# A change to a kernel

A Trainium2 kernel in raw Bass. Each change is traced through the code before it is run; then its result is given, and at the end why.

## The inputs

From the reference program:

~~~python
D_MODEL = 1024
BATCH = 1
SEQ = 1024
DEPTH = 1
GRID_W = 64
CTX_LEN = 256
HEAD_DIM = 64
ATTN_WIDTH = D_MODEL // 2
N_Q_HEADS = ATTN_WIDTH // HEAD_DIM
N_KV_HEADS = N_Q_HEADS // 4
Q_PER_KV = N_Q_HEADS // N_KV_HEADS
KV_WIDTH = N_KV_HEADS * HEAD_DIM
WINDOW = 128
BLOCK = 128
ROPE_BASE = 10000.0
RWKV_WIDTH = D_MODEL // 2
RWKV_HEAD_DIM = 64
RWKV_HEADS = RWKV_WIDTH // RWKV_HEAD_DIM
DECAY_LORA = 32
ICLR_LORA = 32
GATE_LORA = 96
RWKV_IN_WIDTH = 3 * RWKV_WIDTH + DECAY_LORA + ICLR_LORA + GATE_LORA
SHORT_CONV = 3
N_BRANCHES = 2
IN_WIDTH = ATTN_WIDTH + 2 * KV_WIDTH + RWKV_IN_WIDTH + N_BRANCHES * D_MODEL
D_FF = 4 * D_MODEL
N_MOD = 6
NORM_EPS = 1e-6
LNX_EPS = 1e-5 * RWKV_HEAD_DIM
IN_SPLITS = [ATTN_WIDTH, ATTN_WIDTH + KV_WIDTH, ATTN_WIDTH + 2 * KV_WIDTH,
             ATTN_WIDTH + 2 * KV_WIDTH + RWKV_IN_WIDTH]
DEPTH_2 = 2
SGU_HEADS = 4
SGU_HEAD_DIM = 64
SGU_W = SGU_HEADS * SGU_HEAD_DIM
CHUNK = 128
FNET_GROUPS = 4
FNET_GROUP_DIM = 64
V_DIM = 128
def setup_inputs(seed=0):
    out = dict(first_inputs(seed))
    for name, value in second_inputs(seed + 1).items():
        if name != "x":
            out[name + "_2"] = value
    return out
def setup_inputs(seed=0):
    import zlib
    import numpy as np
    out = dict(_drawn_inputs(seed))
    spreads = {}
    factors = {'ctx': 4.329,
     'norm1_g': 3.337,
     'sink': 64.0,
     'decay_w0': 3.139,
     'decay_w2': 3.361,
     'k_k': 8.0,
     'k_a': 2.74,
     'lnx_w': 8.0,
     'lnx_b': 8.0,
     'ctx_2': 7.539,
     'c_ctx_2': 3.0,
     'b_ada_2': 4.355,
     'sgu_norm_2': 8.0,
     'b_sgu_2': 8.0,
     'q_lora_norm_2': 8.0,
     'kv_lora_norm_2': 8.0,
     'q_norm_2': 8.0,
     'k_norm_2': 8.0}
    for name, (base, spread) in spreads.items():
        noise = np.random.default_rng([zlib.crc32(name.encode()), seed]).standard_normal(out[name].shape)
        drawn = base * np.exp(spread * noise) if base else spread * noise
        out[name] = jnp.asarray(drawn.astype(out[name].dtype))
    for name, factor in factors.items():
        out[name] = (out[name] * factor).astype(out[name].dtype)
    return out
~~~

## The kernel

This version passes the check below. Parts that the changes do not touch are left out, as marked.

~~~python
from contextlib import ExitStack
import numpy as np
import concourse.bass as bass
from concourse import mybir
F32 = mybir.dt.float32
I32 = mybir.dt.int32
U32 = mybir.dt.uint32
F32R = mybir.dt.float32r
ALU = mybir.AluOpType
ACT = mybir.ActivationFunctionType
AX = mybir.AxisListType
P = 128
D = 1024
KT = D // P
L = 1024
C = 256
T = L + C
# ... lines 18 to 26 left out
    def __init__(self, nc, name):
        self.nc, self.name, self.sems, self.stack = nc, name, [], ExitStack()
# ... lines 29 to 31 left out
    def sb(self, name, shape, dt=F32, side="left"):
        return self.stack.enter_context(self.nc.sbuf_tensor(f"{self.name}_{name}", shape, dt, side=side))
    def ps(self, name, shape, dt=F32):
        return self.stack.enter_context(self.nc.psum_tensor(f"{self.name}_{name}", shape, dt))
    def sem(self, name):
        self.sems.append(self.nc.alloc_semaphore(name=f"{self.name}_{name}"))
        return self.sems[-1]
    def slots(self, name, n=2):
        return [self.sem(f"{name}{b}") for b in range(n)]
# ... lines 41 to 46 left out
    def __init__(self, eng, sem, i=None, per=0):
        self.eng, self.sem, self.i, self.per, self.n = eng, sem, i, per, 0
# ... lines 49 to 58 left out
        self.nc, self.stack = nc, ExitStack()
# ... lines 60 to 64 left out
    def load(self, eng, *sources):
        self.parts, c = len(sources), 0
        for x in sources:
            eng.dma_start(self.raw[:, :, c:c + x.shape[2]], x).then_inc(self.full, 16)
            c += x.shape[2]
# ... lines 70 to 77 left out
class SplitWeights:
    def __init__(self, nc, s, kt, ps_full, uses, ahead=None):
# ... lines 80 to 90 left out
    def load(self, sp, b, ordinal, source):
        sp.wait_ge(self.split_done[b], ordinal)
        sp.dma_start(self.raw[b], source).then_inc(self.full[b], 16)
# ... lines 94 to 109 left out
    def multiply(self, pe, b, ordinal, rhs, kt, spans, ps, rows=P, ready=None):
# ... lines 111 to 130 left out
class Modulation:
    W = 512
    BLOCK = 4 * W
    ALL = 6 * D // BLOCK
    def __init__(self, nc, s, ident, conds, w_ada, b_ada, mod, banks, ring=None, part=(0, ALL)):
        self.first, self.BLOCKS = part[0], part[1] - part[0]
        self.LOADS = self.BLOCKS * KT
        self.nc, self.ident, self.conds, self.w_ada, self.b_ada = nc, ident, conds, w_ada, b_ada
        self.mod, self.banks = mod, banks
        self.cond_rows, self.silu_sb = s.sb("cond", [2 * KT, P]), s.sb("silu_sb", [P, KT, 32])
        if ring is None:
            room = s.sb("w_ada", [P, 6, self.BLOCK])
            ring = [room[:, e] for e in range(6)]
        self.w, self.ring = ring, len(ring)
# ... lines 145 to 149 left out
    def load_small(self, eng):
# ... lines 151 to 160 left out
    def load(self, eng):
        for e in range(self.LOADS):
            b, k = self.first + e // KT, e % KT
            if e >= self.ring:
                eng.wait_ge(self.w_used[e % self.ring], e // self.ring)
            eng.dma_start(self.w[e % self.ring], self.w_ada[k * P:(k + 1) * P, b * self.BLOCK:(b + 1) * self.BLOCK]
                          ).then_inc(self.w_full[e % self.ring], 16)
    def pad(self, dve):
        self.nc.vector.memset(self.silu_sb[:], 0.0).then_inc(self.padded, 1)
        self.nc.vector.memset(self.rows[:], 0.0).then_inc(self.padded, 1)
    def turn_conds(self, pe):
        pe.wait_ge(self.cond_loaded, 32)
        self.nc.tensor.transpose(self.banks[0][:, 0:2 * KT], self.cond_rows[:], self.ident[0:2 * KT, 0:2 * KT]
                                 ).then_inc(self.cond_turned, 1)
    def silu(self, act):
        act.wait_ge(self.cond_turned, 1)
        act.wait_ge(self.padded, 1)
        self.nc.scalar.activation(self.silu_sb[:, :, 0:2], self.banks[0][:, 0:2 * KT].rearrange("p (j k) -> p k j", j=2),
                                  ACT.Silu).then_inc(self.silu_done, 1)
    def multiply(self, pe, e):
# ... lines 181 to 183 left out
        pe.wait_ge(self.w_full[e % self.ring], 16 * (e // self.ring + 1))
# ... lines 185 to 188 left out
        mm.then_inc(self.w_used[e % self.ring], 1)
    def read_out(self, dve, b):
        e = b * KT + KT - 1
        dve.wait_ge(self.bias_loaded, 128)
        dve.wait_ge(self.w_used[e % self.ring], e // self.ring + 1)
        self.nc.vector.tensor_tensor(self.rows[:, b], self.banks[b], self.rows[:, b], ALU.add).then_inc(self.read, 1)
    def turn(self, pe, b):
        pe.wait_ge(self.read, b + 1)
        for c in range(4):
            tr = self.nc.tensor.transpose(self.banks[b][:, c * P:(c + 1) * P], self.rows[:, b, c * P:(c + 1) * P],
                                          self.ident)
        tr.then_inc(self.turned, 1)
    def put_out(self, dve, b):
        dve.wait_ge(self.turned, b + 1)
        return self.nc.vector.tensor_copy(
            self.mod[:, 16 * (self.first + b):16 * (self.first + b) + 16].rearrange("p (q c) j -> p q c j", c=4),
            self.banks[b].rearrange("p (c q m) -> p q c m", q=4, m=32)[:, :, :, 0:2])
def first_norm(nc, name, ident, x, ctx, g_vec, conds, w_ada, b_ada, mod, h, room, y):
    TT = T // P
    tiles = [(k, t0, n) for t0, n in CHUNKS for k in range(KT)]
    NU = len(tiles)
    RING = 6
    with Stage(nc, name) as s:
        rows = room[:, 0:TT * D].rearrange("p (t d) -> p t d", t=TT)
        ring = [room[:, (TT + 2 * e) * D:(TT + 2 * e + 2) * D] for e in range(2)] + [
            y[:, 2 * e * D:(2 * e + 2) * D] for e in range(2)]
        more = s.sb("ring", [P, RING - len(ring), 2 * D])
        ring += [more[:, e] for e in range(RING - len(ring))]
# ... lines 217 to 224 stand in the diff
        gained, turned, whole_done, hi_done = s.sem("gained"), s.sem("turned"), s.sem("whole"), s.sem("hi")
        lo_done = s.slots("lo")
        biased, g_turned, g_read = s.sem("biased"), s.sem("g_turned"), s.sem("g_read")
# ... lines 228 to 234 left out
        with nc.Block() as block:
            @block.sync
            def _(sp):
                sp.dma_start(g_rows[:], g_vec.rearrange("(k p) -> k p", p=P)).then_inc(g_loaded, 16)
# ... lines 239 to 243 left out
            def _(pool):
                m.load_small(pool)
                for u in own[1]:
                    lo(pool, 1, u)
            @block.scalar
            def _(act):
# ... lines 250 to 257 left out
                for u, (k, t0, n) in enumerate(tiles):
                    act.wait_ge(whole_done, u + 1)
                    nc.scalar.activation(h[0][:, k, t0:t0 + n], whole[:, u % 4, 0:n], ACT.Copy).then_inc(hi_done, 1)
            @block.tensor
            def _(pe):
                def turn(u):
# ... lines 264 to 266 left out
                    for i in range(n // P):
                        t = t0 // P + i
                        mm = nc.tensor.matmul(ph[:, u % 5, i * P:(i + 1) * P], rows[:, t, k * P:(k + 1) * P],
                                              diag[:, t], start=True, stop=True)
# ... lines 271 to 297 stand in the diff
                nc.vector.reciprocal(rs[:], rs[:]).then_inc(inv_done, 1)
                dve.wait_ge(inv_done, 1)
                for t in range(TT):
# ... lines 301 to 303 left out
                m.put_out(dve, 0).then_inc(biased, 1)
                dve.wait_ge(g_read, 1)
# ... lines 306 to 310 left out
                for u, (k, t0, n) in enumerate(tiles):
# ... lines 312 to 316 left out
                    nc.vector.tensor_scalar(whole[:, u % 4, 0:n], ph[:, u % 5, 0:n], gain[:, j, k:k + 1],
                                            mod[:, k:k + 1, j], ALU.mult, ALU.add).then_inc(whole_done, 1)
                    if u and u - 1 in own[0]:
# ... lines 320 to 328 stand in the diff
        self.nc, self.ones, self.ident, self.groups, self.g_vec, self.ss, self.bc = (nc, ones, ident, groups, g_vec,
                                                                                     ss, bc)
        self.spans = [(n, c0, min(512, gr[2] - c0)) for n, gr in enumerate(groups) for c0 in range(0, gr[2], 512)]
        self.first_tile = [sum(w for _, _, w in self.spans[:m]) // P for m in range(len(self.spans))]
        self.TT = sum(w for _, _, w in self.spans) // P
# ... lines 334 to 349 left out
    def load(self, sp):
        if self.g_vec is not None:
            with self.nc.allow_non_contiguous_dma("a vector into columns"):
                sp.dma_start(self.g[:], self.g_vec.rearrange("(k p) -> p k", p=P)).then_inc(self.g_loaded, 16)
# ... lines 354 to 476 left out
        self.nc, self.ident, self.acc, self.gates, self.norm, self.banks = nc, ident, acc, gates, norm, banks
# ... lines 478 to 481 left out
    def load(self, sp):
        for t in range(T // P):
            if t >= 8:
                sp.wait_ge(self.turned, KT)
            sp.dma_start(self.rows[t % 8], self.acc[t * P:(t + 1) * P, :]).then_inc(self.loaded[t], 16)
# ... lines 487 to 517 left out
        ss, bc, pc = s.ps("ss", [P, 512]), s.ps("bc", [P, 2, 512]), s.ps("pc", [P, C // P, KT, P])
        norm = Norm(nc, s, ones, ident, [(xT, 0, L, xT, None, None)], g_vec, ss, bc)
        side = beside(s, [s.ps("side", [P, 512])[:]])
# ... lines 521 to 523 left out
            def _(sp):
                norm.load(sp)
                for t in range(C // P):
                    sp.dma_start(rows[:, t], ctx[t * P:(t + 1) * P, :]).then_inc(row_loaded[t], 16)
            @block.gpsimd
            def _(pool):
                side.load_small(pool)
                side.load(pool)
# ... lines 532 to 567 left out
    TT = L // P
# ... lines 569 to 571 left out
        pg, ps = s.ps("pg", [P, D]), s.ps("ps", [P, 3, D])
# ... lines 573 to 602 left out
            def _(act):
                act.wait_ge(spread, 1)
                nc.scalar.activation(gate_row[:], pg[:], ACT.Copy).then_inc(gate_ready, 1)
            @block.gpsimd
            def _(pool):
                pool.wait_ge(gate_ready, 1)
                for t in range(1, TT, 2):
                    weigh(pool, 1, t)
# ... lines 611 to 626 left out
            def _(sp):
                sp.dma_start(dst[:], dram).then_inc(loaded, 16)
                sp.wait_ge(loaded, 16)
# ... lines 630 to 635 left out
        part = s.sb("part", [P, 2, 512])
        ps = s.ps("ps", [P, 3, 512])
# ... lines 638 to 661 left out
            def _(pool):
                for m in range(2, NT):
                    w.split(pool, m % 2, m // 2, full=32 * (m // 2 + 1) if m < 4 else 80)
# ... lines 665 to 721 left out
        ps = s.ps("ps", [P, 2, 2, 512])
# ... lines 723 to 726 left out
            def _(sp):
                with sp.Fori(0, NT // 2) as i:
                    for b in range(2):
                        w.load(sp, b, i, by_tiles(w_gl)[:, :, bass.ds(i * (2 * P) + b * P, P)])
                ahead.load(sp, *sources)
            @block.gpsimd
            def _(pool):
                with pool.Fori(1, NT // 2) as i:
                    for b in range(2):
                        w.split(pool, b, i)
                ahead.split(pool)
            @block.tensor
            def _(pe):
                with pe.Fori(0, NT // 2) as i:
                    for b in range(2):
                        pe.wait_ge(ps_free[b], i)
                        w.multiply(pe, b, i, h, KT, LAT, ps[:, b])
            @block.vector
            def _(dve):
                for b in range(2):
                    w.first_low(dve, b)
# ... lines 748 to 766 left out
        ps = s.ps("ps", [P, 2, 3, 512])
        cw_loaded, zeroed, tail_conv = s.sem("cw"), s.sem("zeroed"), s.sem("tail")
# ... lines 769 to 790 left out
            def _(pool):
                with pool.Fori(1, 7) as i:
                    for b in range(2):
                        w.split(pool, b, i)
# ... lines 795 to 849 left out
def window_attention(nc, name, cst, ident, qT, kT, v, sink, yT, ahead, source):
# ... lines 851 to 865 left out
    with Stage(nc, name) as s:
# ... lines 867 to 878 left out
        side_done = s.sem("side")
        o_done, turned_out, y_copied, chain_sem = s.sem("o"), s.sem("turned_out"), s.sem("y_copied"), s.sem("chain")
        with nc.Block() as block:
            @block.sync
            def _(sp):
                sp.dma_start(window[:], cst["window"][:, 1]).then_inc(loaded, 16)
                sp.dma_start(sk[:], sink.partition_broadcast(P)).then_inc(loaded, 16)
                ahead.load(sp, source)
            @block.gpsimd
            def _(pool):
                ahead.split(pool)
# ... lines 890 to 982 left out
            def _(dve):
# ... lines 984 to 1032 left out
                for u in range(len(STEPS)):
# ... lines 1034 to 1036 left out
                    if u and u % 4 == 0:
                        copy_out(u // 4 - 1)
                    if u + 2 < len(STEPS):
# ... lines 1040 to 1046 stand in the diff
    with Stage(nc, name) as s:
        kvec, g2 = s.sb("kvec", [P, 4]), s.sb("g2", [96, 512])
# ... lines 1049 to 1055 stand in the diff
                                                        s.sem("spread"), s.sem("keys"))
        g_ready, g_done, g_copied = s.sem("g_ready"), s.sem("g_done"), s.sem("g_copied")
        g_stored = s.slots("g_stored")
        with nc.Block() as block:
            @block.sync
            def _(sp):
# ... lines 1062 to 1077 stand in the diff
                        act.wait_ge(summed, q - 2)
                    nc.scalar.activation(sq[:, q % 3, 0:n], kk[:, m, t0:t0 + n], ACT.Square).then_inc(squared, 1)
                act.wait_ge(clamped, 1)
                nc.scalar.activation(rs[:], rs[:], ACT.Sqrt).then_inc(rooted, 1)
                for m in range(4):
# ... lines 1083 to 1099 stand in the diff
                    for c in range(n // P):
# ... lines 1101 to 1110 stand in the diff
                        pe.wait_ge(keys_done, q - 2)
                    for c in range(n // P):
                        for j in range(2):
                            mm = nc.tensor.matmul(bc[64 * j:64 * j + 64, q % 3, c * P:(c + 1) * P],
# ... lines 1115 to 1134 stand in the diff
                nc.vector.reciprocal(rs[:], rs[:]).then_inc(inv_done, 1)
                for q, (m, t0, n) in enumerate(units):
# ... lines 1137 to 1142 stand in the diff
        self.names, self.since = [x for x in names if x not in late], since
    def at(self, i, *name, ahead=0):
        return self.before(i + ahead) + (self.names if i + ahead < self.since else self.late).index(name) + 1
# ... lines 1146 to 1148 left out
RCH = 64
HALF_E = 0.5 * float(np.exp(-0.5))
def recurrence(nc, name, eye, masks, reset, lora_w, ka, rkv, kk, lora_in, S, y, w):
# ... lines 1152 to 1166 left out
    with Stage(nc, name) as s:
        banks = [s.ps(f"ps{d}", [P, 4, 512]) for d in dirs]
# ... lines 1169 to 1171 left out
        dve_chain, passed = s.slots("dve_chain"), s.sem("passed")
# ... lines 1173 to 1188 left out
        with nc.Block() as block:
            @block.tensor
            def _(pe):
                def lora(i, ahead, q):
# ... lines 1193 to 1204 left out
                def turn(i, final):
# ... lines 1206 to 1352 left out
            def _(dve):
# ... lines 1354 to 1382 left out
                def turn(i, final):
# ... lines 1384 to 1414 left out
                    for c in cs:
                        for d in dirs:
# ... lines 1417 to 1428 left out
                            nc.vector.tensor_tensor(S[:, d], S[:, d], end, ALU.mult).then_inc(dve_done[d], 1)
# ... lines 1430 to 1433 left out
            def _(pool):
                def gates(i, ahead, d):
# ... lines 1436 to 1444 left out
                    nc.gpsimd.tensor_tensor(kn, kn, rkv[:, 4:8, t], ALU.mult).then_inc(pool_ahead[d], 1)
# ... lines 1446 to 1449 left out
                def turn(i, final):
# ... lines 1451 to 1455 left out
                    for d in dirs:
                        nc.gpsimd.tensor_copy(w[d]["v"], rkv[:, 8:12, bass.ds(tokens(i, d), P)]).then_inc(pool_done[d], 1)
                    for lv in range(LEVELS):
                        for d in dirs:
# ... lines 1460 to 1466 left out
                            nc.gpsimd.tensor_tensor(b["lv"][:, lv % 2], b["ab"][:, :, 0],
                                                    masks[:, d, lv].unsqueeze(1).to_broadcast([P, 8, RCH]), ALU.mult
                                                    ).then_inc(pool_done[d], 1)
# ... lines 1470 to 1483 stand in the diff
                lwa=[2, 4, P], e=[2, 4, P], en=[4, P], end=[4, 2], kr=[4, 2, 2, RCH], bn=[2, 4, P], v=[4, P],
# ... lines 1485 to 1529 stand in the diff
    LNX_EPS = 1e-5 * 64
    NU = len(units)
    with Stage(nc, name) as s:
        vec_rows, vec = s.sb("vec_rows", [16, P]), s.sb("vec", [P, 6, 4])
        lora_w = s.sb("lora_w", [65, 2, 512])
# ... lines 1535 to 1538 left out
        pm, pb, pa = s.ps("pm", [P, 512]), s.ps("pb", [P, 512]), s.ps("pa", [P, 2, 512])
        ss = s.ps("ss", [P, 4 * NU, 2])
        vec_loaded, loaded, zeroed, g_loaded, vec_done = (s.sem("vec_loaded"), s.sem("loaded"), s.sem("zeroed"),
                                                          s.slots("g_loaded", 4), s.sem("vec"))
# ... lines 1543 to 1552 left out
        side = beside(s, [px[:, b] for b in range(3)])
        bc = [pm[:], pb[:], pa[:, 0], pa[:, 1]]
# ... lines 1555 to 1558 left out
        with nc.Block() as block:
            @block.gpsimd
            def _(pool):
                nc.gpsimd.memset(lora_w[:], 0.0).then_inc(zeroed, 1)
# ... lines 1563 to 1576 left out
            def _(sp):
                for j, v in enumerate((k_a, r_k.rearrange("h k -> (h k)"), lnx_w, lnx_b)):
                    sp.dma_start(vec_rows[4 * j:4 * j + 4], v.rearrange("(k p) -> k p", p=P)).then_inc(vec_loaded, 16)
                sp.dma_start(ones64[:], cst["ones64"]).then_inc(loaded, 16)
                sp.wait_ge(zeroed, 1)
                for d in range(2):
                    sp.dma_start(lora_w[32:64, d], iclr_a2[d]).then_inc(loaded, 16)
                    sp.dma_start(lora_w[64:65, d], iclr_a0[d:d + 1]).then_inc(loaded, 16)
                def part(dram, q):
# ... lines 1586 to 1588 left out
                for q in range(4):
                    sp.dma_start(g[:, q], part(g_dram, q)).then_inc(g_loaded[q], 16)
                ya.load(sp)
                for q in range(4, NU):
                    sp.wait_ge(done, q - 3)
                    sp.dma_start(g[:, q % 4], part(g_dram, q)).then_inc(g_loaded[q % 4], 16)
# ... lines 1595 to 1715 left out
        ps = s.ps("ps", [P, 2, len(spans), 512])
# ... lines 1717 to 1721 left out
            def _(sp):
                w.load(sp, 1, 0, source(1))
                with sp.Fori(1, tiles // 2) as i:
                    for b in range(2):
                        w.load(sp, b, i, source(i * 2 + b))
            @block.gpsimd
            def _(pool):
                with pool.Fori(1, tiles // 2) as i:
                    for b in range(2):
                        w.split(pool, b, i)
# ... lines 1732 to 1765 left out
        for x, gate, t0, n in parts:
# ... lines 1767 to 1771 left out
class BranchAhead:
    def __init__(self, nc, name, dram, mats):
        self.stack, self.dram, self.mats = ExitStack(), dram, mats
        self.room = self.stack.enter_context(nc.sbuf_tensor(name, [P, 4, L], F32, side=RIGHT))
        self.w = self.stack.enter_context(nc.sbuf_tensor(name + "_w", [P, 2, 4, P], F32, side=RIGHT))
        self.loaded = nc.alloc_semaphore(name=name + "_loaded")
    def load(self, sp):
        sp.dma_start(self.room[:], by_tiles(self.dram)).then_inc(self.loaded, 16)
        for j in range(2):
            sp.dma_start(self.w[:, j], by_tiles(self.mats[j])[:, :, 0:P]).then_inc(self.loaded, 16)
# ... lines 1782 to 1788 left out
        part = s.sb("part", [P, 2, L])
        rows = s.sb("rows", [P, 4, D])
        ps = s.ps("ps", [P, 2, 4, 512])
# ... lines 1792 to 1893 left out
        ps = s.ps("ps", [P, 2, 2, 512])
        ss, bc = s.ps("ss", [P, 512]), s.ps("bc", [P, 2, 512])
# ... lines 1896 to 1921 left out
            def _(pool):
                tiles(pool, lambda b, q, i: w.split(pool, b, up_no(q, i)),
                      lambda b, q, i: w.split(pool, b, down_no(q, i)))
# ... lines 1925 to 2003 left out
        ss = s.sb("ss", [P, rows])
        groups = [(*gr[:3], h, *gr[4:]) for gr in groups]
        bank = s.ps("bank", [P, 8, 512])
        ps, pv = bank[:, 0:6].rearrange("p (a c) t -> p a c t", a=2), bank[:, 6:8]
# ... lines 2008 to 2039 left out
            def _(pool):
                for m in range(len(TILES) + 2):
                    w.split(pool, m % 2, m // 2, full=16 * (m // 2 + 1) + (16 if m in (7, 9) else 0))
# ... lines 2043 to 2141 left out
        self.nc, self.ones, self.ident, self.parts, self.rs, self.sq, self.ss = nc, ones, ident, parts, rs, sq, ss
        self.units = [(i, t0, n) for i, (_, _, _, _, spans) in enumerate(parts) for t0, n in spans]
        self.first = [sum(n for _, _, n in self.units[:u]) // P for u in range(len(self.units))]
        TT = sum(n for _, _, n in self.units) // P
# ... lines 2146 to 2170 left out
        for i, (_, _, width, _, _) in enumerate(self.parts):
# ... lines 2172 to 2180 left out
    def enter(self, s, bc):
        self.bc, self.g = bc, s.sb("norm_g", [P, len(self.parts), 2])
        self.loaded, self.spread, self.done = s.sem("norm_loaded"), s.sem("norm_spread"), s.sem("norm_done")
    def load(self, sp):
        with self.nc.allow_non_contiguous_dma("a vector into columns"):
            for i, (_, tiles, _, vec, _) in enumerate(self.parts):
                sp.dma_start(self.g[:, i, 0:tiles], vec.rearrange("(k p) -> p k", p=P)).then_inc(self.loaded, 16)
    def spreads(self, pe):
        for u, (_, _, n) in enumerate(self.units):
# ... lines 2190 to 2208 left out
        self.nc, self.ident, self.uT, self.vn, self.mixT, self.pT, self.pz = nc, ident, uT, vn, mixT, pT, pz
# ... lines 2210 to 2224 left out
    def turn(self, pe):
        pe.wait_ge(self.loaded, 96)
        for h in range(4):
            tr = self.nc.tensor.transpose(self.pT[:, h * P:(h + 1) * P], self.wr[:, h], self.ident)
        tr.then_inc(self.turned, 1)
# ... lines 2230 to 2255 left out
        self.nc, self.cst, self.fT, self.mixT, self.sines = nc, cst, fT, mixT, sines
        self.pz, self.pm, self.py, self.pmid = pz, pm, py, pmid
# ... lines 2258 to 2281 left out
        for q, (t0, n, h, _) in enumerate(self.HT):
# ... lines 2283 to 2287 left out
        for q, (t0, n, h, _) in enumerate(self.HT):
# ... lines 2289 to 2304 left out
        for q, (_, _, h, _) in enumerate(self.HT):
# ... lines 2306 to 2313 left out
        for q, (_, _, h, _) in enumerate(self.HT):
# ... lines 2315 to 2340 left out
        for q, (_, _, h, _) in enumerate(self.HT):
# ... lines 2342 to 2345 left out
        py, sines = self.py, self.sines
        for q, (t0, n, h, _) in enumerate(self.HT):
# ... lines 2348 to 2358 left out
        gate = TokenGate(nc, s, ident, *gate_of, bank[:, 3], bank[:, 4:6])
# ... lines 2360 to 2362 left out
            def _(sp):
                norms.load(sp)
                gate.load(sp)
                four.load(sp)
                load_ahead(sp)
# ... lines 2368 to 2377 left out
            def _(act):
                gate.copy(act)
                four.keep(act)
                four.keep_sines(act)
            @block.vector
            def _(dve):
                norms.scale(dve)
                four.fold_even(dve)
                gate.apply(dve)
                four.write(dve)
            @block.gpsimd
            def _(pool):
                four.fold_odd(pool)
# ... lines 2391 to 2400 left out
    columns = [0] + [sum(x[2] for x in units[:e]) // P for e in part_end]
# ... lines 2402 to 2413 left out
        raw, side = s.sb("raw", [P, 2, W]), s.sb("side", [P, 2, W])
# ... lines 2415 to 2421 left out
        ss = [bank[:, 6 + j, 0:2 * (columns[j + 1] - columns[j])].rearrange("p (c h) -> p c h", h=2) for j in range(2)]
# ... lines 2423 to 2426 left out
                                                       s.sem("side"), s.sem("rope_out"))
# ... lines 2428 to 2633 left out
def attend(nc, name, ident, q_nope, q_rope, k_nope, k_rope, v, q0, blocks, k0, mixT, ahead=None, source=None):
# ... lines 2635 to 2642 left out
    with Stage(nc, name) as s:
# ... lines 2644 to 2653 left out
        with nc.Block() as block:
            @block.sync
            def _(sp):
                if ahead is not None:
                    ahead.load(sp, source)
            @block.gpsimd
            def _(pool):
                if ahead is not None:
                    ahead.split(pool)
# ... lines 2663 to 2719 left out
            def _(act):
                for u in range(len(PAIRS)):
# ... lines 2722 to 2725 left out
                    for j in heads:
                        if nt > SPLIT:
# ... lines 2728 to 2730 left out
                            nc.scalar.activation(probT[:, j, SPLIT:nt], pS[:, j, SPLIT * P:NK].rearrange(
                                "p (k t) -> p k t", t=P), ACT.Copy).then_inc(copied_a[j], 1)
# ... lines 2733 to 2776 left out
def col(mod, n, j=0):
    return mod[:, n * KT:(n + 1) * KT, j]
def first_mixers(nc, cst, ident, ones, a, scratch, mod, next_mod, branches):
    w_in = a["w_in"][0]
    c_rw = WQ + 2 * WKV
    def sb(stack, name, shape, dt=F32):
        return stack.enter_context(nc.sbuf_tensor(name, shape, dt))
    y = branches.enter_context(nc.sbuf_tensor("y", [P, 4, L], F32, side=RIGHT))
    with ExitStack() as recur:
        lora_in = sb(recur, "lora_in", [65, T])
        rkv = sb(recur, "rkv", [P, 12, T])
        with ExitStack() as with_h:
            lora_a, lora_b = flat(y[:])[:, 0:T], flat(y[:])[0:32, T:2 * T]
# ... lines 2790 to 2797 left out
            project_qkv(nc, "qkv", cst, ident, h, w_in, qT, kT, v, flat(y[:]), ahead)
            ahead = WeightsAhead(nc, "rkv_first", KT)
            window_attention(nc, "window", cst, ident, qT, kT, v, a["sink"][0], y, ahead, cols[:, :, c_rw:c_rw + P])
            project_rwkv(nc, "rkv", h, w_in[:, c_rw:c_rw + WRW], a["conv_w"][0], rkv, lora_a, lora_b, ahead, y[:],
# ... lines 2802 to 2811 stand in the diff
                           lambda *args: Modulation(nc, args[0], ident, (a["c_2"][0], a["c_ctx_2"]), a["w_ada_2"][0],
                                                    a["b_ada_2"][0], next_mod, *args[1:]))
    return y, ya
def first_rest(nc, ident, ones, a, scratch, mod, xT, y, ya, branches):
    def sb(stack, name, shape, dt=F32):
        return stack.enter_context(nc.sbuf_tensor(name, shape, dt))
# ... lines 2818 to 2833 left out
def choose_tokens(nc, name, ones, ident, norm_groups, w_router, groups, idx, gain, quarter_idx, h_dram, acc_dram,
                  load_ahead, beside=None):
# ... lines 2836 to 2843 left out
    with Stage(nc, name) as s:
# ... lines 2845 to 2854 left out
        ps = s.ps("ps", [P, 2, KT, P])
        norm = Norm(nc, s, ones, ident, norm_groups, None, ps[:, 0, 0:4].rearrange("p k t -> p (k t)"),
                    pT[:].rearrange("p (b t) -> p b t", b=3))
        row_turned, row_copied, row_stored = s.sem("row_turned"), s.sem("row_copied"), s.slots("row_stored")
        zero_set, zero_stored = s.sem("zero_set"), s.sem("zero_stored")
        side = None if beside is None else beside(s, [pT[:, b * 512:(b + 1) * 512] for b in range(3)])
# ... lines 2861 to 2886 left out
            def _(pool):
                nc.gpsimd.memset(zero[:], 0.0).then_inc(zero_set, 1)
                if side is not None:
                    side.load_small(pool)
                    side.load(pool)
# ... lines 2892 to 3027 left out
class ExpertWeights:
    PIECES = KT // 2
    def __init__(self, nc, name, w_gate, w_up):
        self.stack, self.mats = ExitStack(), (w_gate, w_up)
        self.room = self.stack.enter_context(nc.sbuf_tensor(name + "_room", [P, self.PIECES, 2, 1024], F32, side=RIGHT))
        self.full = [nc.alloc_semaphore(name=f"{name}_full{c}") for c in range(self.PIECES)]
# ... lines 3034 to 3036 left out
    def load(self, sp, e, c):
        for j, w in enumerate(self.mats):
            sp.dma_start(self.room[:, c, :, j * FE:(j + 1) * FE],
                         w[e].rearrange("(k p) f -> p k f", p=P)[:, 2 * c:2 * c + 2]).then_inc(self.full[c], 16)
# ... lines 3041 to 3325 left out
    def sb(stack, name, shape, dt=F32, side="left"):
        return stack.enter_context(nc.sbuf_tensor(nm + name, shape, dt, side=side))
# ... lines 3328 to 3383 left out
    scratch = {name: nc.dram_tensor("s_" + name, shape, F32, kind="Internal").ap()
               for name, shape in (("gates", (2 * D, L)), ("g", (512, L)), ("ya", (512, L)),
                                   ("h", (T, D)), ("acc", (T, D)))}
    with ExitStack() as stack:
        def sb(name, shape):
            return stack.enter_context(nc.sbuf_tensor(name, shape, F32))
        ident, ones = sb("ident", [P, P]), sb("ones", [P, P])
        mod, mods = sb("mod", [P, 6 * KT, 2]), [sb("mod2_0", [P, 6 * KT, 2])]
# ... lines 3392 to 3435 left out
    masks = np.zeros((2, 8, 64, 64), f)
    for lv in range(6):
        b = 1 << lv
        masks[0, lv] = (i // b % 2 == 1) & (j // b == i // b - 1)
    masks[0, 6], masks[0, 7] = j < i, j <= i
    masks[1] = masks[0].transpose(0, 2, 1)
# ... lines 3442 to 3462 left out
    arrays, a, cst = {}, {}, {}
# ... lines 3464 to 3474 left out
~~~

## The check

Each version is built for the chip and then run in the instruction-level simulator with its race detector on. The run must end, and the outputs must be finite and agree with the reference within bounds. A version can fail by a data race, a semaphore race, a deadlock, NaN or inf, wrong values, a read of memory that it has not written, or a refusal by the build. The simulator fills memory that was never written with NaN and refuses most reads of bytes that still belong to an earlier tile.

## Change 1, to the kernel above

~~~diff
--- before.py
+++ after.py
@@ -217,8 +217,8 @@
         g_rows, g, gain = s.sb("g_rows", [KT, P]), s.sb("g", [P, KT]), s.sb("gain", [P, 2, KT])
         sq, rs, diag = s.sb("sq", [P, D]), s.sb("rs", [P, TT]), s.sb("diag", [P, TT, P])
         whole = s.sb("whole", [P, 4, 512])
-        pm, ph = s.ps("pm", [P, 3, 512]), s.ps("ph", [P, 5, 512])
-        m = Modulation(nc, s, ident, conds, w_ada, b_ada, mod, [pm[:, b] for b in range(3)], ring)
+        pm, ph = s.ps("pm", [P, 2, 512]), s.ps("ph", [P, 5, 512])
+        m = Modulation(nc, s, ident, conds, w_ada, b_ada, mod, [pm[:, 0]], ring, part=(0, 1))
         g_loaded, row_loaded = s.sem("g"), s.slots("row", TT)
         squared, mean_done, rooted, inv_done, diag_done = (s.sem("squared"), s.sem("mean"), s.sem("rooted"),
                                                            s.sem("inv"), s.sem("diag"))
@@ -271,27 +271,19 @@
                     mm.then_inc(turned, 1)
                 m.turn_conds(pe)
                 pe.wait_ge(g_loaded, 16)
-                nc.tensor.transpose(pm[:, 2, 0:KT], g_rows[:], ident[0:KT, 0:KT]).then_inc(g_turned, 1)
+                nc.tensor.transpose(pm[:, 1, 0:KT], g_rows[:], ident[0:KT, 0:KT]).then_inc(g_turned, 1)
                 for e in range(KT):
                     m.multiply(pe, e)
                 m.turn(pe, 0)
                 pe.wait_ge(diag_done, 1)
                 pe.wait_ge(g_read, 1)
-                e = KT
                 for u in range(NU):
                     turn(u)
-                    if u >= 5 and u % 2:
-                        m.multiply(pe, e)
-                        e += 1
-                for e in range(e, m.LOADS):
-                    m.multiply(pe, e)
-                for b in range(1, m.BLOCKS):
-                    m.turn(pe, b)
             @block.vector
             def _(dve):
                 m.pad(dve)
                 dve.wait_ge(g_turned, 1)
-                nc.vector.tensor_copy(g[:], pm[:, 2, 0:KT]).then_inc(g_read, 1)
+                nc.vector.tensor_copy(g[:], pm[:, 1, 0:KT]).then_inc(g_read, 1)
                 dve.wait_ge(squared, TT)
                 nc.vector.tensor_scalar(rs[:], rs[:], 1.0 / D, EPS, ALU.mult, ALU.add).then_inc(mean_done, 1)
                 dve.wait_ge(rooted, 1)
@@ -320,9 +312,6 @@
                         lo(dve, 0, u - 1)
                 if NU - 1 in own[0]:
                     lo(dve, 0, NU - 1)
-                for b in range(1, m.BLOCKS):
-                    m.read_out(dve, b)
-                    m.put_out(dve, b)
 class Norm:
     PAIRS = KT // 2
     def __init__(self, nc, s, ones, ident, groups, g_vec, ss, bc, work=None):
@@ -1040,7 +1029,52 @@
                         maxima(u + 2)
                 outputs(len(STEPS) - 1)
                 copy_out(NB - 1)
-def prepare_recurrence(nc, name, cst, ident, rkv, lora_a, lora_b, k_k, gate_g2, kk, lora_in, g_dram):
+class RecurrenceConstants:
+    def __init__(self, nc, name, stack):
+        def sb(x, shape, dt=F32):
+            return stack.enter_context(nc.sbuf_tensor(f"{name}_{x}", shape, dt))
+        self.nc = nc
+        self.masks = sb("masks", [P, 2, 8, RCH], mybir.dt.bfloat16)
+        self.eye = sb("eye", [P, RCH])
+        self.reset = sb("reset", [P, 512], mybir.dt.bfloat16)
+        self.lora_w = sb("lora_w", [65, 2, 2, 512])
+        self.ka = sb("ka", [P, 2, 4])
+        self.S = sb("S", [P, 2, 4, RCH])
+    def enter(self, s):
+        self.masks32 = s.sb("masks32", [P, 2, 8, RCH])
+        self.ka_loaded, self.lora_loaded, self.mask_loaded = s.sem("ka"), s.sem("lora"), s.sem("mask")
+        self.zeroed, self.started, self.eye_loaded = s.sem("zeroed"), s.sem("started"), s.sem("eye")
+    def start(self, pool):
+        self.nc.gpsimd.memset(self.lora_w[:], 0.0).then_inc(self.started, 1)
+    def load(self, sp, cst, decay_w0, decay_w2, iclr_a0, iclr_a2, k_a):
+        with self.nc.allow_non_contiguous_dma("a vector into columns"):
+            sp.dma_start(self.ka[:, 0], k_a.rearrange("(k p) -> p k", p=P)).then_inc(self.ka_loaded, 16)
+        sp.dma_start(self.masks32[:], cst["masks"]).then_inc(self.mask_loaded, 16)
+        for h in range(2):
+            sp.dma_start(self.eye[64 * h:64 * h + 64], cst["ident"][0:64, 0:64]).then_inc(self.eye_loaded, 16)
+        sp.wait_ge(self.started, 1)
+        for d in range(2):
+            sp.dma_start(self.lora_w[0:32, d, 0], decay_w2[d]).then_inc(self.lora_loaded, 16)
+            sp.dma_start(self.lora_w[32:64, d, 1], iclr_a2[d]).then_inc(self.lora_loaded, 16)
+            sp.dma_start(self.lora_w[64:65, d, 0], decay_w0[d:d + 1]).then_inc(self.lora_loaded, 16)
+            sp.dma_start(self.lora_w[64:65, d, 1], iclr_a0[d:d + 1]).then_inc(self.lora_loaded, 16)
+    def landed(self, sp):
+        sp.wait_ge(self.lora_loaded, 128)
+        sp.wait_ge(self.eye_loaded, 32)
+    def reset_states(self, dve):
+        nc = self.nc
+        nc.vector.memset(self.reset[:], 1.0).then_inc(self.zeroed, 1)
+        nc.vector.memset(self.S[:], 0.0)
+        dve.wait_ge(self.zeroed, 1)
+        nc.vector.memset(self.reset[:].rearrange("p (a t) -> p a t", t=RCH)[:, :, 0:1], 0.0)
+    def derive(self, dve):
+        nc = self.nc
+        dve.wait_ge(self.ka_loaded, 16)
+        nc.vector.tensor_scalar(self.ka[:, 1], self.ka[:, 0], -1.0, 1.0, ALU.mult, ALU.add)
+        dve.wait_ge(self.mask_loaded, 16)
+        nc.vector.tensor_copy(self.masks[:], self.masks32[:])
+def prepare_recurrence(nc, name, cst, ident, rkv, lora_a, lora_b, k_k, gate_g2, kk, lora_in, g_dram, consts, vectors,
+                       beside, y):
     units = [(m, t0, n) for m in range(4) for t0, n in CHUNKS]
     TT = T // P
     first = [m * TT + t0 // P for m, t0, _ in units]
@@ -1049,7 +1083,11 @@
         pick = s.sb("pick", [P, 2])
         sq, rs = s.sb("sq", [P, 3, 512]), s.sb("rs", [P, 4 * TT, 2])
         hg, gout = s.sb("hg", [96, L]), s.sb("gout", [P, 2, L])
-        ss, bc, pg = s.ps("ss", [P, 4 * TT, 2]), s.ps("bc", [P, 3, 512]), s.ps("pg", [P, 2, 2, 512])
+        ss, bc, pg = s.ps("ss", [P, 4 * TT, 2]), s.ps("bc", [P, 3, 512]), s.ps("pg", [P, 2, 512])
+        pm = s.ps("pm", [P, 2, 512])
+        consts.enter(s)
+        side = beside(s, [pm[:, b] for b in range(2)])
+        lora_read = s.sem("lora_read")
         loaded, scaled, squared, summed, picked = (s.sem("loaded"), s.sem("scaled"), s.sem("squared"),
                                                    s.sem("summed"), s.sem("picked"))
         clamped, rooted, inv_done, spread, keys_done = (s.sem("clamped"), s.sem("rooted"), s.sem("inv"),
@@ -1062,16 +1100,27 @@
                 with nc.allow_non_contiguous_dma("a vector into columns"):
                     sp.dma_start(kvec[:], k_k.rearrange("(k p) -> p k", p=P)).then_inc(loaded, 16)
                 sp.dma_start(g2[:], gate_g2).then_inc(loaded, 16)
+                consts.load(sp, cst, *vectors)
                 for m in range(4):
                     sp.wait_ge(g_copied, m + 1)
                     sp.dma_start(g_dram[m * P:(m + 1) * P, :], gout[:, m % 2]).then_inc(g_stored[m % 2], 16)
                 for b in range(2):
                     sp.wait_ge(g_stored[b], 32)
+                consts.landed(sp)
+            @block.gpsimd
+            def _(pool):
+                consts.start(pool)
+                side.load_small(pool)
+                side.load(pool)
+                pool.wait_ge(g_ready, 1)
+                pool.wait_ge(lora_read, 2)
+                nc.gpsimd.memset(y, 0.0)
             @block.scalar
             def _(act):
                 nc.scalar.activation(hg[0:64, :], lora_a[64:128, 0:L], ACT.Sigmoid)
                 nc.scalar.activation(hg[64:96, :], lora_b[0:32, 0:L], ACT.Sigmoid).then_inc(g_ready, 1)
-                nc.scalar.activation(lora_in[0:32, :], lora_a[0:32, :], ACT.Tanh)
+                nc.scalar.activation(lora_in[0:32, :], lora_a[0:32, :], ACT.Tanh).then_inc(lora_read, 1)
+                side.silu(act)
                 for q, (m, t0, n) in enumerate(units):
                     act.wait_ge(scaled, q + 1)
                     if q >= 3:
@@ -1083,17 +1132,18 @@
                     act.wait_ge(g_done, m + 1)
                     if m >= 2:
                         act.wait_ge(g_stored[m % 2], 16)
-                    nc.scalar.activation(gout[:, m % 2], pg[:, m % 2].rearrange("p c t -> p (c t)"), ACT.Copy
+                    nc.scalar.activation(gout[:, m % 2], pg[:].rearrange("p c t -> p (c t)"), ACT.Copy
                                          ).then_inc(g_copied, 1)
             @block.tensor
             def _(pe):
                 def gate(m):
-                    if m >= 2:
-                        pe.wait_ge(g_copied, m - 1)
+                    if m:
+                        pe.wait_ge(g_copied, m)
                     for c in range(2):
-                        mm = nc.tensor.matmul(pg[:, m % 2, c], g2[:, m * P:(m + 1) * P], hg[:, c * 512:(c + 1) * 512],
+                        mm = nc.tensor.matmul(pg[:, c], g2[:, m * P:(m + 1) * P], hg[:, c * 512:(c + 1) * 512],
                                               start=True, stop=True)
                     mm.then_inc(g_done, 1)
+                side.turn_conds(pe)
                 pe.wait_ge(picked, 1)
                 for q, (m, t0, n) in enumerate(units):
                     pe.wait_ge(squared, q + 1)
@@ -1101,10 +1151,12 @@
                         mm = nc.tensor.matmul(ss[:, first[q] + c], sq[:, q % 3, c * P:(c + 1) * P], pick[:],
                                               start=True, stop=True)
                     mm.then_inc(summed, 1)
+                    if q % 3 == 2:
+                        side.multiply(pe, q // 3)
                 pe.wait_ge(loaded, 32)
                 pe.wait_ge(g_ready, 1)
                 gate(0)
-                gate(1)
+                e = 4
                 pe.wait_ge(inv_done, 1)
                 for q, (m, t0, n) in enumerate(units):
                     if q >= 3:
@@ -1115,20 +1167,30 @@
                                                   rs[:, first[q] + c, j:j + 1].to_broadcast([P, 64]), ident,
                                                   start=True, stop=True, tile_position=(0, 64 * j))
                     mm.then_inc(spread, 1)
-                    if q in (3, 6):
+                    if q in (2, 5, 8):
                         gate(q // 3 + 1)
+                    if q % 2:
+                        side.multiply(pe, e)
+                        e += 1
+                for e in range(e, side.LOADS):
+                    side.multiply(pe, e)
+                    if e == KT + 4:
+                        side.turn(pe, 0)
+                side.turn(pe, 1)
             @block.vector
             def _(dve):
                 for j in range(2):
                     nc.vector.memset(pick[64 * j:64 * j + 64, 1 - j:2 - j], 0.0)
                     last = nc.vector.memset(pick[64 * j:64 * j + 64, j:j + 1], 1.0)
                 last.then_inc(picked, 1)
+                side.pad(dve)
                 dve.wait_ge(loaded, 32)
                 for m, t0, n in units:
                     nc.vector.tensor_scalar(kk[:, m, t0:t0 + n], rkv[:, 4 + m, t0:t0 + n], kvec[:, m:m + 1], None,
                                             ALU.mult).then_inc(scaled, 1)
-                nc.vector.tensor_copy(lora_in[32:64, :], lora_a[32:64, :])
+                nc.vector.tensor_copy(lora_in[32:64, :], lora_a[32:64, :]).then_inc(lora_read, 1)
                 nc.vector.memset(lora_in[64:65, :], 1.0)
+                consts.reset_states(dve)
                 dve.wait_ge(summed, len(units))
                 nc.vector.tensor_scalar(rs[:], ss[:], 1e-24, None, ALU.max).then_inc(clamped, 1)
                 dve.wait_ge(rooted, 1)
@@ -1137,6 +1199,10 @@
                     dve.wait_ge(spread, q + 1)
                     nc.vector.tensor_tensor(kk[:, m, t0:t0 + n], kk[:, m, t0:t0 + n], bc[:, q % 3, 0:n], ALU.mult
                                             ).then_inc(keys_done, 1)
+                consts.derive(dve)
+                for b in range(2):
+                    side.read_out(dve, b)
+                    side.put_out(dve, b)
 class Order:
     def __init__(self, names, late=(), since=0):
         self.late = names
@@ -1470,14 +1536,8 @@
                         if lv >= LEVELS - 2 and not final:
                             gates(i, 1, lv - (LEVELS - 2))
                 all_turns(pool, prepare, turn)
-def run_recurrences(nc, name, cst, ident, rkv, kk, lora_in, decay_w0, decay_w2, iclr_a0, iclr_a2, k_a, y):
+def run_recurrences(nc, name, consts, rkv, kk, lora_in, y):
     with Stage(nc, name) as s:
-        masks = s.sb("masks", [P, 2, 8, RCH], mybir.dt.bfloat16)
-        eye = s.sb("eye", [P, RCH])
-        reset = s.sb("reset", [P, 512], mybir.dt.bfloat16)
-        lora_w = s.sb("lora_w", [65, 2, 2, 512])
-        ka = s.sb("ka", [P, 2, 4])
-        S = s.sb("S", [P, 2, 4, RCH])
         w = []
         for d in range(2):
             t = {n: s.sb(f"{n}{d}", [P, *shape]) for n, shape in dict(
@@ -1485,45 +1545,8 @@
                 ab=[8, 2, RCH], an=[8, 2, RCH], tok=[3, 8, RCH], lv=[2, 8, RCH], x=[2, 8, RCH],
                 t=[8, RCH]).items()}
             w.append({n: x[:] for n, x in t.items()})
-        with Stage(nc, name + "_init") as s2:
-            masks32 = [w[d]["ab"].rearrange("p s q i -> p (s q i)")[:, 0:512].rearrange("p (l i) -> p l i", i=64)
-                       for d in range(2)]
-            ka_loaded, lora_loaded, mask_loaded = s2.sem("ka"), s2.sem("lora"), s2.slots("mask")
-            zeroed, started = s2.sem("zeroed"), s2.sem("started")
-            eye_loaded = s2.sem("eye")
-            with nc.Block() as block:
-                @block.gpsimd
-                def _(pool):
-                    nc.gpsimd.memset(lora_w[:], 0.0).then_inc(started, 1)
-                @block.sync
-                def _(sp):
-                    with nc.allow_non_contiguous_dma("a vector into columns"):
-                        sp.dma_start(ka[:, 0], k_a.rearrange("(k p) -> p k", p=P)).then_inc(ka_loaded, 16)
-                    for d in range(2):
-                        sp.dma_start(masks32[d], cst["masks"][:, d]).then_inc(mask_loaded[d], 16)
-                    for h in range(2):
-                        sp.dma_start(eye[64 * h:64 * h + 64], cst["ident"][0:64, 0:64]).then_inc(eye_loaded, 16)
-                    sp.wait_ge(started, 1)
-                    for d in range(2):
-                        sp.dma_start(lora_w[0:32, d, 0], decay_w2[d]).then_inc(lora_loaded, 16)
-                        sp.dma_start(lora_w[32:64, d, 1], iclr_a2[d]).then_inc(lora_loaded, 16)
-                        sp.dma_start(lora_w[64:65, d, 0], decay_w0[d:d + 1]).then_inc(lora_loaded, 16)
-                        sp.dma_start(lora_w[64:65, d, 1], iclr_a0[d:d + 1]).then_inc(lora_loaded, 16)
-                    sp.wait_ge(lora_loaded, 128)
-                    sp.wait_ge(eye_loaded, 32)
-                @block.vector
-                def _(dve):
-                    nc.vector.memset(reset[:], 1.0).then_inc(zeroed, 1)
-                    dve.wait_ge(zeroed, 1)
-                    nc.vector.memset(reset[:].rearrange("p (a t) -> p a t", t=RCH)[:, :, 0:1], 0.0)
-                    nc.vector.memset(S[:], 0.0)
-                    nc.vector.memset(y[:], 0.0)
-                    dve.wait_ge(ka_loaded, 16)
-                    nc.vector.tensor_scalar(ka[:, 1], ka[:, 0], -1.0, 1.0, ALU.mult, ALU.add)
-                    for d in range(2):
-                        dve.wait_ge(mask_loaded[d], 16)
-                        nc.vector.tensor_copy(masks[:, d], masks32[d])
-        recurrence(nc, name + "_all", eye[:], masks, reset[:], lora_w, ka, rkv, kk, lora_in, S, y, w)
+        c = consts
+        recurrence(nc, name + "_all", c.eye[:], c.masks, c.reset[:], c.lora_w, c.ka, rkv, kk, lora_in, c.S, y, w)
 def recurrence_outputs(nc, name, cst, ident, rkv, lora_in, iclr_a0, iclr_a2, k_a, r_k, lnx_w, lnx_b, g_dram, y, ya,
                        beside):
     units = [(m, c) for m in range(4) for c in range(2)]
@@ -2802,10 +2825,13 @@
                          scratch["ya"])
         with ExitStack() as with_k:
             kk = sb(with_k, "kk", [P, 4, T])
+            consts = RecurrenceConstants(nc, "rec", with_k)
             prepare_recurrence(nc, "keys", cst, ident, rkv, lora_a, lora_b, a["k_k"][0], a["gate_g2"][0], kk, lora_in,
-                               scratch["g"])
-            run_recurrences(nc, "rec", cst, ident, rkv, kk, lora_in, a["decay_w0"][0], a["decay_w2"][0],
-                            a["iclr_a0"][0], a["iclr_a2"][0], a["k_a"][0], y)
+                               scratch["g"], consts, [a[x][0] for x in ("decay_w0", "decay_w2", "iclr_a0", "iclr_a2",
+                                                                        "k_a")],
+                               lambda s, banks: Modulation(nc, s, ident, (a["c"][0], a["c_ctx"]), a["w_ada"][0],
+                                                           a["b_ada"][0], mod, banks, part=(1, 3)), y[:])
+            run_recurrences(nc, "rec", consts, rkv, kk, lora_in, y)
         ya = BranchAhead(nc, "ya", scratch["ya"], (a["w_branch_attn"][0], a["w_branch_rwkv"][0]))
         recurrence_outputs(nc, "rec_out", cst, ident, rkv, lora_in, a["iclr_a0"][0], a["iclr_a2"][0], a["k_a"][0],
                            a["r_k"][0], a["lnx_w"][0], a["lnx_b"][0], scratch["g"], y, ya,
~~~

### Trace

1. Hunks in order.
 - `first_norm`: `pm` shrinks from 3 banks to 2. The `Modulation` takes `[pm[:, 0]]` and `part=(0, 1)`, and the g transpose moves to `pm[:, 1]`. PE drops the multiplies from e = 8 on and the turns of blocks 1 and 2; DVE drops their read_out/put_out.
 - New `RecurrenceConstants`: masks, eye, reset, lora_w, ka, S, plus the staging tile `masks32` and six semaphores.
 - `prepare_recurrence`: `pg` goes from 4 banks to 2, `pm` is new with 2, `lora_read` is new, and a gpsimd block is added that zeroes y. A side `Modulation` with `part=(1, 3)` is threaded through PE, ACT, DVE and Pool. The gates are rescheduled.
 - `run_recurrences` loses its tiles and its init stage.
 - The caller passes the constants, vectors, lambda and `y[:]`.

2. `first_norm` counts. BLOCKS = 1-0 = 1 and LOADS = 8. PE runs `for e in range(KT)`, which is 0..7, then `m.turn(pe, 0)`. With a ring of 6, loads 6 and 7 wait for w_used[0] and w_used[1] at 1, met by multiplies 0 and 1. `put_out(dve, 0)` writes mod columns 0..15, and the loop reads `mod[:, k:k + 1, j]` for k below 8. The waits for blocks 1 and 2 leave with their increments. PSUM is 2+5 = 7 banks. The g transpose in bank 1 is read by DVE after `g_turned`, and nothing else printed writes that bank.

3. Are mod columns 16..47 needed before they are written? `put_out` with first = 1 writes 16..31 and 32..47 in `prepare_recurrence`. The stages between are called with no `mod` in the printed lines. `first_rest`, which takes `mod`, runs later.

4. PSUM in the keys stage: ss is 4*10*2*4 = 320 bytes, so 1 bank; bc 3, pg 2, pm 2. The total is 8 of 8, which fits.

5. SBUF in the keys stage, KiB per partition: rkv 60, lora_in 5, kk 20, y 16, constants 2+0.25+1+8+2 = 13.3, masks32 4. The stage's own g2 2, sq 6, hg 4, gout 8 and small tiles make 20.4. The side has w_ada 6*2048*4 = 48, cond 0.5, silu 1, and rows about 4 if they are [P, 2, 512]. With ident, ones and mods near 2 the sum is about 194, against the roughly 208 usable that the Trainium skill's SBUF page gives. Margin is about 14, unless an unseen long-lived tile exists.

6. Single `pg`. CHUNKS over T = 1280 gives 512, 512, 256, so there are 12 units. `if q in (2, 5, 8): gate(q // 3 + 1)` gives gates 1, 2, 3, after gate(0). Gate m waits `g_copied` ≥ m, so ACT has copied m-1 out of both banks. Could PE then block ACT? The ACT copies follow the Sqrt, which needs `clamped`, which needs `summed` 12. PE gave those twelve before gate(0), and gate(0) waits for no copy. Copy 2 waits `g_stored[0]` ≥ 16 from SP's store 0, which needs `g_copied` 1. No cycle.

7. Side multiplies. The first loop at q = 2, 5, 8, 11 gives e = 0, 1, 2, 3. The second starts at `e = 4`; odd q = 1, 3, 5, 7, 9, 11 give 4..9. The tail runs 10..15. Every e in 0..15 occurs once, in order. Loads on Pool: e = 15 waits w_used[3] ≥ 2, which multiplies 3 and 9 give. PE's multiply 9 waits w_full[3] ≥ 32, from load 9, which waits only for multiply 3. Free.

8. Turns and reads. At e == 12 PE does `side.turn(pe, 0)` and waits `read` ≥ 1. DVE's `read_out(0)` needs w_used[7 % 6 = 1] ≥ 2, met by multiplies 1 and 7. DVE is ahead of it only in keys (spread 12, all issued before the tail) and `consts.derive` (DMAs only). Then `put_out(0)` needs turned 1. `read_out(1)` needs w_used[3] ≥ 3, met by 3, 9, 15; PE reaches 15 after the turn. `turn(1)` waits read 2. No deadlock. Block 0 is in pm bank 0; block 1, e = 8..15, should go to bank 1. The multiply's bank line is left out, but `read_out` takes `self.banks[b]` after e = b*KT+7, which agrees. DVE reading bank 0 beside PE writing bank 1 is no collision.

9. Start-up ring. ACT `side.silu` waits `cond_turned` and `padded` 1. PE's transpose waits `cond_loaded` 32 from Pool's load_small. Its inner waits are left out; if it waits on `padded`, DVE's `side.pad` comes after memsets only, with no wait in front. The silu read of pm bank 0 precedes the first multiply through a wait on `silu_done` in left-out lines 181-183, the same body `first_norm` uses with bank 0. The first square on ACT now follows silu, and PE does turn_conds before waiting for squares, so nothing circles.

10. y aliasing. lora_a and lora_b lie in `flat(y[:])`, columns 0..2559, so Pool's `memset(y, 0.0)` destroys them. Readers: two Sigmoids, the Tanh, and the DVE copy of rows 32:64. Pool waits `g_ready` 1 (second Sigmoid), then `lora_read` 2: one from Tanh, one from the copy. Can one engine alone supply 2? Each increments once, so 2 means both. The first Sigmoid has no increment of its own; it precedes two incrementing ACT instructions on a queue the skill's PSUM page calls strict FIFO. The shown kk code reads rkv, not y. This closes at `pool.wait_ge(lora_read, 2)`. The memset is on SBUF, legal for GpSimd, and precedes the next stage through the block's end.

11. Constants. Pool's lora_w memset comes first in its queue, then SP's `wait_ge(self.started, 1)` and eight DMAs, 8*16 = 128, matched by `landed`. Eye gets 2*16 = 32. ka and masks32 are awaited by DVE on their own semaphores at 16, one DMA each. The masks32 shape [P, 2, 8, 64] matches `cst["masks"]`, formerly sliced `[:, d]` into 8 by 64. Does `reset` get its strided zero after the ones? `dve.wait_ge(self.zeroed, 1)` stands between; S is written in between and is independent. The vector list order equals the parameters of `load`. RCH is defined later in the module but is used only when methods run.

12. Removed init: the old masks32 also wrote 512 of 1024 columns of w[d]["ab"]. Could the recurrence have read those unwritten? Its writers are left out; the other half of `ab` had no initial value at all, so an accidental reliance would be narrow. This stays a small open risk. S, y, reset, masks, ka, eye and lora_w are all still written before `recurrence`.

13. Bias count. `read_out` waits `bias_loaded` 128 for any BLOCKS. Lines 151-160 are left out; a one-bank side exists already in the norm stage, so parts with fewer blocks are in use. Whether the bias offset honours `first` is unseen, though `load` and `put_out` do use it. Names `rec_masks`, `rec_S` and the like do not meet the tiles of stage `rec`, such as `rec_e0`.

14. Weighing: no printed line gives a fault. The riskiest new access is the Pool memset over y while lora_a and lora_b live there, closed by `pool.wait_ge(g_ready, 1)` and `pool.wait_ge(lora_read, 2)`. Remaining doubt lies in the unseen `load_small`, SBUF space and the `ab` tiles. The forecast is that it passes.

Verdict before the run: it passes the check (chance of passing: 85 in 100).

### Result

The version passed the check. It also gave the right result on a Trainium2 chip.

## Why change 1 passed

A near version deadlocked:

~~~text
DeadlockException: Deadlock detected!
simulate(): machine quiescent with 14 timeline(s) still parked — deadlock:
  Core 0: PE waits for DVE, DVE waits for PE.
  The program has branches, so an instruction said to be still to come may never run.
  Core 0: PE is stuck at I-4416 (Matmult, kernel.py:198): keys_mod_read (Sem123) is 1 and must be >= 2. DVE I-4486 (TensorTensor, kernel.py:194) would add 1, but comes 2 instructions after I-4483, where DVE is stuck.
  Core 0: DVE is stuck at I-4483 (TensorCopy, kernel.py:203): keys_mod_turned (Sem124) is 0 and must be >= 1. PE I-4419 (Matmult, kernel.py:198) would add 1, but comes 3 instructions after I-4416, where PE is stuck.
[cut]
~~~

From that version to this one:

~~~diff
--- before.py
+++ after.py
@@ -1175,5 +1175,5 @@
                 for e in range(e, side.LOADS):
                     side.multiply(pe, e)
-                    if e == KT + 1:
+                    if e == KT + 4:
                         side.turn(pe, 0)
                 side.turn(pe, 1)
~~~

The fragile place is where `side.turn(pe, 0)` fires on PE. The spread loop starts at `e = 4` and advances on six odd q, so it issues multiplies 4 to 9. The tail `for e in range(e, side.LOADS)` therefore runs 10 to 15. The line `if e == KT + 4:` is true at 12, so block 0 is turned once, after its last multiply (7) and before `side.turn(pe, 1)`.

The near version tested `KT + 1`, which is 9. The tail never takes that value, so the turn is never issued. PE goes on to `side.turn(pe, 1)`, whose `pe.wait_ge(self.read, b + 1)` needs 2. DVE has done `read_out` of block 0 (read is 1) and stands in `put_out` of block 0 at `dve.wait_ge(self.turned, b + 1)`. The message shows exactly this: `keys_mod_read` is 1 and must be 2, and `keys_mod_turned` is 0 and must be 1. Both increments it names lie behind the two stuck instructions.

The deciding rule comes from the code: an equality test inside a loop acts only if the range contains the value. The message confirms its effect.

The trace in hindsight. The forecast was right. Steps 7 and 8 decided it: the tail "runs 10..15" and the turn comes "At e == 12". The trace never states the membership of 12 in that range as a test of its own, though both numbers stand there. The result settles the open doubts for this version: the left-out lines behind `load_small`, `silu` and the bank choice (steps 8, 9, 13), the space sum of about 194 KiB with its guessed `rows` (step 5), and the lost writes to `ab` (step 12). Those closures rested partly on lines not printed. The chip run gave the right result as well.

To carry over. When a one-time step is placed by an equality test inside the remainder of a loop whose counter an earlier loop has advanced, compute the remainder's first and last value and check that the constant lies between them. Then check that the other engine's wait on that step comes after what the step itself waits for.
